# A change to a kernel

A Trainium2 kernel in raw Bass. Each change is traced through the code before it is run; then its result is given, and at the end why.

## The inputs

From the reference program:

~~~python
D_MODEL = 2048
BATCH = 1
SEQ = 512
DEPTH = 1
HEAD_DIM = 128
GDN_HEADS = 8
GDN_WIDTH = GDN_HEADS * HEAD_DIM
GDN_CONV = 4
GDN_CHUNK = 64
MOBA_HEADS = 8
MOBA_WIDTH = MOBA_HEADS * HEAD_DIM
MOBA_BLOCK = 256
MOBA_TOPK = 3
MOBA_QCHUNK = 32
ROPE_THETA = 10000.0
EPS = 1e-6
N_BRANCH = 2
SPLIT_SIZES = [3 * GDN_WIDTH, GDN_WIDTH, GDN_HEADS, GDN_HEADS,
               3 * MOBA_WIDTH, MOBA_WIDTH, N_BRANCH * D_MODEL]
SPLIT_POINTS = [int(s) for s in np.cumsum(SPLIT_SIZES)[:-1]]
IN_COLS = int(sum(SPLIT_SIZES))
kernel_name = "hybrid_gdn_moba_gated_merge"
_drawn_inputs = setup_inputs
def setup_inputs(seed: int = 0) -> dict:
    key = jax.random.key(seed)
    ks = jax.random.split(key, 14)
    f32 = jnp.float32
    x = jax.random.normal(ks[0], (BATCH, SEQ, D_MODEL), f32)
    norm_w = 1.0 + 0.02 * jax.random.normal(ks[1], (DEPTH, D_MODEL), f32)
    w_in = jax.random.normal(ks[2], (DEPTH, D_MODEL, IN_COLS), f32) * D_MODEL ** -0.5
    gdn_conv_w = jax.random.normal(ks[3], (DEPTH, GDN_CONV, 3 * GDN_WIDTH), f32) * GDN_CONV ** -0.5
    gdn_a_log = jnp.log(jax.random.uniform(ks[4], (DEPTH, GDN_HEADS), f32, 1.0, 16.0))
    dt = jnp.exp(jax.random.uniform(ks[5], (DEPTH, GDN_HEADS), f32, np.log(1e-3), np.log(1e-1)))
    gdn_dt_bias = dt + jnp.log(-jnp.expm1(-dt))
    gdn_norm_w = 1.0 + 0.02 * jax.random.normal(ks[6], (DEPTH, HEAD_DIM), f32)
    moba_q_norm_w = 1.0 + 0.02 * jax.random.normal(ks[7], (DEPTH, HEAD_DIM), f32)
    moba_k_norm_w = 1.0 + 0.02 * jax.random.normal(ks[8], (DEPTH, HEAD_DIM), f32)
    w_out_gdn = jax.random.normal(ks[9], (DEPTH, GDN_WIDTH, D_MODEL), f32) * GDN_WIDTH ** -0.5
    w_out_moba = jax.random.normal(ks[10], (DEPTH, MOBA_WIDTH, D_MODEL), f32) * MOBA_WIDTH ** -0.5
    w_o = jax.random.normal(ks[11], (DEPTH, D_MODEL, D_MODEL), f32) * D_MODEL ** -0.5
    return {"x": x, "norm_w": norm_w, "w_in": w_in, "gdn_conv_w": gdn_conv_w,
            "gdn_a_log": gdn_a_log, "gdn_dt_bias": gdn_dt_bias, "gdn_norm_w": gdn_norm_w,
            "moba_q_norm_w": moba_q_norm_w, "moba_k_norm_w": moba_k_norm_w,
            "w_out_gdn": w_out_gdn, "w_out_moba": w_out_moba, "w_o": w_o}
def setup_inputs(seed=0):
    import zlib
    import numpy as np
    out = dict(_drawn_inputs(seed))
    spreads = {}
    factors = {'norm_w': 5.157, 'gdn_norm_w': 8.0, 'moba_q_norm_w': 8.0, 'moba_k_norm_w': 8.0}
    for name, (base, spread) in spreads.items():
        noise = np.random.default_rng([zlib.crc32(name.encode()), seed]).standard_normal(out[name].shape)
        drawn = base * np.exp(spread * noise) if base else spread * noise
        out[name] = __import__('jax').numpy.asarray(drawn.astype(out[name].dtype))
    for name, factor in factors.items():
        out[name] = (out[name] * factor).astype(out[name].dtype)
    return out
~~~

## The kernel

This version passes the check below. Parts that the changes do not touch are left out, as marked.

~~~python
from contextlib import ExitStack
import numpy as np
import concourse.bass as bass
from concourse import mybir
F32 = mybir.dt.float32
F32R = mybir.dt.float32r
ALU = mybir.AluOpType
ACT = mybir.ActivationFunctionType
AX_X = mybir.AxisListType.X
P = 128
D = 2048
T = 512
NT = T // P
KT = D // P
H = 8
# ... lines 16 to 33 left out
COLS = 512
UK = 2
UNIT = UK * COLS
RINGS = 4
SLOT_A, SLOT_B, SLOT_C = range(3)
NP = 7
P11, P12, PS1, PS2, PS4, PS3, P22 = range(NP)
SOURCE = (SLOT_A, SLOT_C, SLOT_B, SLOT_B, SLOT_C, SLOT_A, SLOT_C)
PAIR = (0, 1, 2, 0, 2, 0, 1)
FRESH = (True, True, True, False, False, False, True)
G_QUADS, Y_QUADS, W_QUADS = 4, 4, 2
Y0, YB, W0 = G_QUADS, G_QUADS + 2, G_QUADS + Y_QUADS
NQ = W0 + W_QUADS
BLOCK_E, BLOCK_ROW, BLOCK_COL = (0, 2, 1, 0), (0, 0, 1, 1), (0, 1, 1, 0)
BLOCK_PRODUCT = (P12, PS4, PS3, P22)
LEAD = RINGS
def ku(q):
    return 2 if Y0 <= q < W0 else 4
def unit(q, p=0, j=0):
    return sum(NP * ku(i) for i in range(q)) + p * ku(q) + j
def ended(q, p):
    return unit(q, p, ku(q) - 1) + 1
def formed(q, i, j):
    return sum(4 * ku(b) for b in range(q)) + i * ku(q) + j + 1
def op_loads(q, j, slot, nth):
    quads = sum(j < ku(b) for b in range(q))
    before = (1, N1 // RING, 1)[slot]
    return 16 * (before + (2, 1, 3)[slot] * quads + nth + 1)
def place(n):
    for q in range(NQ):
        if n < unit(q + 1):
            p, j = divmod(n - unit(q), ku(q))
# ... lines 66 to 71 stand in the diff
           (OF_MERGED, PS1): 20, (OF_MERGED, PS3): 21, (OF_MERGED, PS2): 22, (OF_MERGED, PS4): 23}
PART_FREE = ((ended(3, P11), ended(3, P11), ended(3, P12), ended(3, P12), ended(3, PS3), ended(3, PS3), ended(3, P22)),
             (ended(3, PS1), ended(3, PS1), ended(3, PS2), ended(3, PS2), ended(3, P22), ended(5, PS1), ended(5, PS4)))
HI_AT = {unit(3, PS3, 0): (OF_A, P11), unit(3, PS3, 1): (OF_A, P12), unit(3, PS3, 2): (OF_A, PS1),
         unit(3, P22, 0): (OF_A, PS2), unit(4, P11, 0): (OF_A, PS4), unit(4, P11, 1): (OF_A, PS3),
         unit(4, P12, 1): (OF_A, P22),
         unit(4, PS4, 0): (OF_B, P11), unit(4, PS4, 1): (OF_B, P12), unit(4, PS3, 0): (OF_B, PS1),
         unit(4, PS3, 1): (OF_B, PS2), unit(4, P22, 0): (OF_B, PS4), unit(5, PS3, 0): (OF_B, PS3),
         unit(5, P22, 1): (OF_B, P22)}
(C_ID, C_TRIU, C_DMASK, C_CMASK, C_STRICT, C_M16, C_L32, C_L64) = range(8)
NCONST = 8
(HC_G, HC_CG, HC_B, HC_NB, HC_NBE, HC_KD, HC_GL) = range(7)
NHC = 7
RING = 4
R_CONV, R_GW, R_QW, R_KW = 0, 96, 97, 98
SEMS = """
 ident_loaded consts rope_loaded nw_loaded rows_loaded rows_T rows_ready
 x_loaded0 x_loaded1 x_loaded2 x_loaded3 x_rstd x_scaled_a x_scaled_b
 x_T x_hi x_lo w16_loaded w16_hi w16_lo ba_mm ba_copied ba_step hc_set sets
 raw_loaded0 raw_loaded1 raw_loaded2 raw_loaded3
 hi_ready lo_ready win_done win_evac
 hcol cgrow_mm cg_arg cg_eg cg_dt cg_dts
 conv clampd sig silu sqd sq_hi sq_lo ss_mm rn_ln rn norm
 kT_mm kdec kk_mm kkd qk_mm qkd qdec UT_mm Ln LT_mm Ud Ld X1 L32m L64m
 n1_mm L2 U2 n2_mm X2 L4 U4 n3_mm X4 L8 n4_mm X8 ma_mm Y XT mb_mm X
 vT_mm vb ks_mm vbk vn_mm vn st_mm st o_mm o_sq o_hi o_lo o_ss o_ln o_rn o_1 o_2 o_out
 zclamp zsig zs
 b_sq b_hi b_lo b_ss b_ln b_rn b_n b_cos b_sinlo b_sinhi b_rope bvT_mm bvT
# ... lines 100 to 106 stand in the diff
    xs = x[0]
    outs = out[0]
    w_in3 = w_in[0].rearrange("(k p) c -> p k c", p=P)
    wg3 = w_out_gdn[0].rearrange("(k p) c -> p k c", p=P)
    wm3 = w_out_moba[0].rearrange("(k p) c -> p k c", p=P)
    wo3 = w_o[0].rearrange("(k p) c -> p k c", p=P)
    o_dram = nc.dram_tensor("branch_outputs", (2 * H, P, T), F32, kind="Internal").ap()
    g_dram = nc.dram_tensor("gates", (G_QUADS, 4, P, 2 * COLS), F32, kind="Internal").ap()
    own_dram = nc.dram_tensor("row_sums", (4, P, 8, HALF), F32, kind="Internal").ap()
    m_dram = nc.dram_tensor("branch_a", (2, 4, P, 2 * COLS), F32, kind="Internal").ap()
    ctx = ExitStack()
    with ctx:
        def sb(name, shape, dt=F32, at=ctx):
            return at.enter_context(nc.sbuf_tensor(name, shape, dt))
        s = {n: ctx.enter_context(nc.semaphore(n)) for n in SEMS}
        bank = [ctx.enter_context(nc.psum_tensor(f"bank{i}", [P, 512], F32)) for i in range(8)]
        PJ = bank[0:2]
        G0, G1, G2 = bank[2:5]
        A0, A1, A2 = bank[5:8]
        def sb_both(name, shape, at):
            rounded = ExitStack()
            r = sb(name + "_r", shape, F32R, at=rounded)
            rounded.close()
            return sb(name, shape, at=at), r
        h_hi32, h_hi = sb_both("h_hi", [P, KT, T], ctx)
        h_lo32, h_lo = sb_both("h_lo", [P, KT, T], ctx)
        late = ExitStack()
# ... lines 134 to 138 left out
        E = [sb(f"e_block{i}", [P, 2, COLS], at=late) for i in range(3)]
# ... lines 140 to 246 left out
        def merged_hi_plane(p):
            return {P11: region(h_hi, 0, 0), P12: region(h_hi, 1, 0), PS1: S[:, 0, 0], PS2: S[:, 1, 0], PS4: S[:, 1, 1],
                    PS3: region(h_hi, 0, 1), P22: region(h_hi, 1, 1)}[p]
        def merged_lo_plane(p):
            return {P11: S[:, 2, 0], P12: S[:, 2, 1], PS1: S[:, 0, 1], PS2: region(h_lo, 0, 0), PS4: region(h_lo, 1, 0),
                    PS3: region(h_lo, 0, 1), P22: region(h_lo, 1, 1)}[p]
        def merged_f32(p):
            return {P11: region(h_lo32, 0, 0), P12: region(h_lo32, 1, 0), PS1: region(h_hi32, 1, 1),
                    PS2: region(h_lo32, 0, 0), PS4: region(h_lo32, 1, 0), PS3: region(h_lo32, 0, 1),
                    P22: region(h_lo32, 1, 1)}[p]
        def left(q, p, k, t):
# ... lines 258 to 263 left out
            if p in (PS1, PS2, PS4):
                i = (PS1, PS2, PS4).index(p)
                return sums(i, 0)[:, k, tok], sums(i, 1)[:, k, tok]
            kh, th = {P11: (0, 0), P12: (1, 0), PS3: (0, 1), P22: (1, 1)}[p]
# ... lines 268 to 284 left out
        def flat(e):
            return e[:].rearrange("p t c -> p (t c)")
# ... lines 287 to 289 left out
        e_stored = (s["e_stored0"], s["e_stored1"], s["e_stored2"])
        gate_loaded = (s["gate_loaded0"], s["gate_loaded1"])
        x_res = (s["x_res0"], s["x_res1"], s["x_res2"])
        def stored(q, i):
            return 16 * ((2 * q + 1, q + 1, q + 1, 2 * q + 2)[i])
        block = ctx.enter_context(nc.Block())
        @block.sync
        def _(sp):
# ... lines 298 to 325 left out
            sp.dma_start(alog, gdn_a_log.broadcast_to([P, H])).then_inc(s["rows_loaded"], 16)
            sp.dma_start(dtb, gdn_dt_bias.broadcast_to([P, H])).then_inc(s["rows_loaded"], 16)
            load(1, 1, w_in3[:, :, STRIPES[1][1]:STRIPES[1][1] + P])
            sp.dma_start(cst[:], consts[:, C_ID + 1:, :]).then_inc(s["consts"], 16)
            for w in range(2, RING):
                load(w, w, w_in3[:, :, STRIPES[w][1]:STRIPES[w][1] + P])
            sp.wait_ge(s["x_T"], 4 * NT)
            sp.dma_start(cossin[:], rope).then_inc(s["rope_loaded"], 16)
            for w in range(RING, NW):
                slot_free(w)
                load(w, w % RING, w_in3[:, :, STRIPES[w][1]:STRIPES[w][1] + P])
            with sp.Fori(1, H) as i:
                head_loads(i)
            def load_op(q, slot, nth, kb, cb, j):
                sp.dma_start(ops[:, slot, j, :].rearrange("p (k c) -> p k c", k=UK), right(q, kb, cb, j))\
                    .then_inc(op_loaded[slot][j], 16)
            def load_first(q):
                for j in range(ku(q)):
                    if q == 0:
                        sp.wait_ge(s["win_done"], N1 - 3 + j // 2)
                    else:
                        sp.wait_ge(s["op_lo"], unit(q - 1, PS3, min(j, ku(q - 1) - 1)) + 1)
                    load_op(q, SLOT_A, 0, 0, 0, j)
            def load_second(q):
                for j in range(ku(q)):
                    if q == 0:
                        sp.wait_ge(s["win_done"], N1 - 1 + j // 2)
# ... lines 353 to 359 stand in the diff
                    if q == 0:
                        sp.wait_ge(s["win_done"], N1 - 1 + j // 2)
# ... lines 362 to 368 stand in the diff
                    sp.wait_ge(s["t_formed"], formed(q, 0, j))
                    sp.wait_ge(s["op_lo"], unit(q, P11, j) + 1)
                    load_op(q, SLOT_A, 1, 0, 1, j)
            def load_again_c(q, nth):
                for j in range(ku(q)):
                    if nth == 1:
                        sp.wait_ge(s["op_lo"], unit(q, P12, j) + 1)
                    else:
                        sp.wait_ge(s["op_lo"], unit(q, PS4, j) + 1)
                        sp.wait_ge(s["t_formed"], formed(q, 2, j))
                    load_op(q, SLOT_C, nth, 1, 2 - nth, j)
            def load_gate(q, i):
                b = 4 * (q - Y0) + i
                if b < 2:
                    sp.wait_ge(s["t_formed"], formed(Y0 - 1, 3, 3))
                    sp.wait_ge(s["op_lo"], unit(Y0 - 1, P22, 3) + 1)
                else:
# ... lines 386 to 394 stand in the diff
                e = BLOCK_E[i]
                if i == 3:
                    sp.wait_ge(e_stored[e], stored(q - 2, 0))
                elif q == W0:
                    sp.wait_ge(s["yT_mm"], 4 + (4, 3, 2)[e])
                else:
                    sp.wait_ge(e_stored[e], stored(q - 3, (3, 2, 1)[e]))
                sp.dma_start(E[e][:], token_block(xs, q, i)).then_inc(x_res[e], 16)
            def quad_loads(q):
                if q >= W0:
                    load_x(q, 0)
                load_again_a(q)
                load_again_c(q, 1)
                if Y0 <= q < W0:
                    load_gate(q, 0)
                    load_gate(q, 1)
                if q == Y0 - 1:
                    sp.wait_ge(s["pe_unit"], ended(q, PS1))
                    sp.wait_ge(s["o_out"], 16 * H)
                    sp.dma_start(stage(0), o_dram[0:H].rearrange("k p t -> p k t")).then_inc(s["stage_a"], 16)
                if q >= W0:
                    load_x(q, 2)
                    load_x(q, 1)
                    load_x(q, 3)
                load_again_c(q, 2)
                if Y0 <= q < W0:
                    load_gate(q, 2)
# ... lines 422 to 425 left out
                if q == Y0 - 1:
                    sp.wait_ge(s["pe_unit"], ended(q, PS4))
                    sp.wait_ge(s["ob_out"], 16 * H)
                    sp.dma_start(stage(1), o_dram[H:].rearrange("k p t -> p k t")).then_inc(s["stage_b"], 16)
# ... lines 430 to 435 left out
            def load_own(i, dst, sem):
                sp.wait_ge(s["own_stored"], 16 * 4)
# ... lines 438 to 441 left out
            load_own(0, sums32(0), s["stage_a"])
# ... lines 443 to 445 left out
            load_own(1, sums32(1), s["stage_b"])
# ... lines 447 to 452 left out
        def _(pool):
# ... lines 454 to 479 left out
                pool.tensor_tensor(q4(lm[2]), q4(Ln), over(plane(C_L64)), ALU.mult).then_inc(s["L64m"], 1)
                if h is last:
                    store_own(1)
                    store_own(2)
                    store_own(3)
                pool.wait_ge(s["rope_loaded"], 16)
                for c, r in ((0, kr), (1, qr)):
                    pool.wait_ge(s["b_n"], 2 * h + c + 1)
                    pool.wait_ge(s["s_mm"], 4 * h)
                    pool.tensor_tensor(r[:], pt[:, c, :], cos, ALU.mult).then_inc(s["b_cos"], 1)
                pool.wait_ge(s["o_2"], h + 1)
                pool.dma_start(o_dram[bass.ds(h, 1)].rearrange("o p t -> p (o t)"), o1[:]).then_inc(s["o_out"], 16)
            last = H - 1
            def store_own(i):
                pool.wait_ge(s["a_step"], (3, 5, 7, 10)[i])
                pool.dma_start(own_dram[i], own).then_inc(s["own_stored"], 16)
            head(0, None)
            with pool.Fori(1, H - 1) as i:
                head(i, i - 1)
            head(last, last - 1)
            pool.wait_ge(s["ob"], H)
            pool.dma_start(o_dram[2 * H - 1], pr1[:]).then_inc(s["ob_out"], 16)
            def store_block(q, i):
                e = BLOCK_E[i]
                if q < Y0:
                    pool.wait_ge(s["g_sig"], 3 * (4 * q + i) + 3)
                    pool.dma_start(g_dram[q, i], flat(E[e])).then_inc(e_stored[e], 16)
# ... lines 507 to 513 stand in the diff
                for i in range(4):
                    store_block(q, i)
            for e in range(3):
                pool.wait_ge(e_stored[e], stored(NQ - 3, (3, 2, 1)[e]))
        @block.tensor
        def _(pe):
            def products(slot, k0, k1):
                for k in range(k0, k1):
                    c = slice(k * P, (k + 1) * P)
                    pe.matmul(PJ[slot % 2][:], w_hi[slot % 2][:, c], h_hi[:, k, :], start=(k == 0), stop=False,
                              skip_group_check=True)
                    pe.matmul(PJ[slot % 2][:], w_hi[slot % 2][:, c], h_lo[:, k, :], start=False, stop=False,
                              skip_group_check=True)
                    mm = pe.matmul(PJ[slot % 2][:], w_lo[slot][:, c], h_hi[:, k, :], start=False, stop=(k == KT - 1),
                                   skip_group_check=True)
                if k1 == KT:
                    mm.then_inc(s["win_done"], 1)
            def products_half(slot, half):
                tok = slice(half * T // 2, (half + 1) * T // 2)
                for k in range(KT):
                    c = slice(k * P, (k + 1) * P)
                    pe.matmul(PJ[slot % 2][:, tok], w_hi[slot % 2][:, c], h_hi[:, k, tok], start=(k == 0), stop=False)
                    pe.matmul(PJ[slot % 2][:, tok], w_hi[slot % 2][:, c], h_lo[:, k, tok], start=False, stop=False)
                    mm = pe.matmul(PJ[slot % 2][:, tok], w_lo[slot][:, c], h_hi[:, k, tok], start=False,
                                   stop=(k == KT - 1))
                return mm
            def window(n, slot, k0, k1):
                if k0 == 0:
# ... lines 542 to 845 left out
            def product_waits(q, p):
                if p == P11:
# ... lines 848 to 852 left out
                elif p == P12:
# ... lines 854 to 863 left out
                elif p == PS2:
# ... lines 865 to 870 left out
                    pe.wait_ge(s["c_add"], 2 * 4 * q + 2)
            def left_waits(q, p):
                if q == 0 and p in (PS1, PS2, PS4, PS3):
                    pe.wait_ge(s["a_lo"], p - 1)
                elif q in (Y0, YB, W0):
                    pe.wait_ge(s["a_lo"], 4 + NP * (Y0, YB, W0).index(q) + p + 1)
            def product_unit(q, p, j):
                n = unit(q, p, j)
                if j == 0:
                    product_waits(q, p)
                    left_waits(q, p)
                pe.wait_ge(s["op_lo"], n + 1)
                kn = UK * ku(q)
                for t in range(2):
                    if n == 0 and t == 1:
                        pe.wait_ge(s["win_evac"], N1)
                    ps = bank[2 * PAIR[p] + t]
                    for kk in range(UK):
                        k = UK * j + kk
                        c = slice(kk * COLS, (kk + 1) * COLS)
                        a_hi, a_lo = left(q, p, k, t)
                        pe.matmul(ps[:], a_hi, ring_hi[:, n % RINGS, c], start=(FRESH[p] and k == 0), stop=False,
                                  skip_group_check=True)
                        pe.matmul(ps[:], a_hi, ring_lo[:, n % RINGS, c], start=False, stop=False,
                                  skip_group_check=True)
                        mm = pe.matmul(ps[:], a_lo, ring_hi[:, n % RINGS, c], start=False, stop=(k == kn - 1),
                                       skip_group_check=True)
# ... lines 898 to 904 stand in the diff
                    for d in range(4):
                        mm = pe.transpose(bank[6 + d // 2][:, (d % 2) * HALF + t * P:(d % 2) * HALF + (t + 1) * P],
                                          e[:, t * COLS + d * P:t * COLS + (d + 1) * P], ident[:])
                mm.then_inc(s["yT_mm"], 1)
            def attention_tail(n):
                if n == 0:
                    scores(last, 0)
                elif n == 1:
                    scores(last, 1)
                elif n == 2:
                    pTs(last, 0)
                    scores(last, 2)
                elif n == 3:
                    pTs(last, 1)
                    scores(last, 3)
                elif n == 4:
                    pTs(last, 2)
                elif n == 5:
                    pTs(last, 3)
                elif n == 6:
                    pv(last)
            for n in range(N_UNITS):
                q, p, j = place(n)
                product_unit(q, p, j)
# ... lines 929 to 935 stand in the diff
            loaded = (s["raw_loaded0"], s["raw_loaded1"], s["raw_loaded2"], s["raw_loaded3"])
            act.preload_act_table_set("natural_log_exp_and_others")
            def split(n, slot, at):
                if not (isinstance(n, int) and n < 2):
                    act.wait_ge(s["win_done"], n - 1)
                act.wait_ge(loaded[slot], 16 * at)
                act.activation(w_hi[slot % 2][:], raw[slot][:], ACT.Copy).then_inc(s["hi_ready"], 1)
            def split_at(n):
                split(n, n % RING, n // RING + 1)
            def sigmoid(ap, sem, n):
                act.activation(ap, ap, ACT.Exp, scale=-1.0).then_inc(sem, 1)
                act.wait_ge(sem, n + 1)
                act.activation(ap, ap, ACT.Ln, bias=1.0).then_inc(sem, 1)
                act.wait_ge(sem, n + 2)
                act.activation(ap, ap, ACT.Exp, scale=-1.0).then_inc(sem, 1)
            def evac(h, w):
                name = STRIPES[w][0]
                act.wait_ge(s["win_done"], h * NW + w + 1)
                if not (isinstance(h, int) and h == 0):
                    if name in ("gk", "gq"):
                        act.wait_ge(s["norm"], 2 * h + w - 1)
                    elif name == "gv":
                        act.wait_ge(s["silu"], 3 * h)
                    elif name == "gz":
                        act.wait_ge(s["o_2"], h)
                    elif name == "bk":
                        act.wait_ge(s["pv_mm"], h)
# ... lines 963 to 1177 left out
            def op_hi(n):
                q, p, j = place(n)
                if n < LEAD:
                    act.wait_ge(s["ma_mm"], 3 * H)
                else:
                    act.wait_ge(s["pe_unit"], n - LEAD + 1)
                if p in (P11, P12, PS4):
                    act.wait_ge(op_loaded[SOURCE[p]][j], op_loads(q, j, SOURCE[p], (P11, P12, PS4).index(p) // 2))
                else:
                    act.wait_ge(s["t_formed"], formed(q, (PS1, PS2, PS3, P22).index(p), j))
                act.activation(ring_hi[:, n % RINGS, :], ops[:, SOURCE[p], j, :], ACT.Copy).then_inc(s["op_hi"], 1)
            head(last, last - 1)
            def copy_out(q, p):
                e = {P11: 0, PS1: 1, PS2: 2, PS3: 0}[p]
                act.wait_ge(s["pe_unit"], ended(q, p))
                if p == PS3:
                    if q < YB:
                        act.wait_ge(e_stored[0], stored(q, 0))
                    else:
                        act.wait_ge(s["yT_mm"], 4 * (q - YB) + 1)
                elif q > 0:
                    i = (3, 2, 1)[e]
                    if q - 1 < YB:
                        act.wait_ge(e_stored[e], stored(q - 1, i))
                    else:
                        act.wait_ge(s["yT_mm"], 4 * (q - 1 - YB) + i + 1)
                for t in range(2):
                    act.activation(E[e][:, t, :], bank[2 * PAIR[p] + t][:], ACT.Copy).then_inc(s["e_copy"], 1)
            def gate_sigmoid(q, i):
                b = 4 * q + i
                act.wait_ge(s["g_clamp"], b + 1)
                sigmoid(flat(E[BLOCK_E[i]]), s["g_sig"], 3 * b)
            def merged_copy(q, i):
                b = 4 * (q - YB) + i
                act.wait_ge(s["yT_mm"], b + 1)
                k = 8 * (q - YB) + 4 * BLOCK_COL[i]
# ... lines 1214 to 1218 left out
            def own_hi(p):
                src, dst = {PS1: (sums32(0), sums(0, 0)), PS2: (sums32(1), sums(1, 0)), PS4: (sums32(2), sums(2, 0)),
                            PS3: (region(h_lo32, 0, 1), region(h_hi, 0, 1))}[p]
                act.wait_ge({PS1: s["stage_a"], PS2: s["stage_b"], PS4: x_res[1], PS3: x_res[2]}[p], 16)
                if p == PS1:
                    act.wait_ge(s["o_ss"], H)
                elif p == PS2:
# ... lines 1226 to 1230 left out
                act.activation(dst, src, ACT.Copy).then_inc(s["a_hi"], 1)
            def merged_hi(p):
                if p in (P11, P12, P22):
                    act.wait_ge(s["mg_copy"], {P11: 4, P12: 12, P22: 16}[p])
                else:
                    act.wait_ge(s["a_step"], STEP_AT[OF_MERGED, p])
                if p == P22:
                    act.wait_ge(s["a_lo"], 4 + 2 * NP + 3)
                act.wait_ge(s["pe_unit"], {P11: ended(YB - 1, P11), P12: ended(W0 - 1, PS3), PS1: ended(W0 - 1, P11),
                                           PS2: ended(W0 - 1, PS1), PS4: ended(W0 - 1, PS2), PS3: ended(W0 - 1, P22),
                                           P22: ended(W0 - 1, PS4)}[p])
                act.activation(merged_hi_plane(p), merged_f32(p), ACT.Copy).then_inc(s["a_hi"], 1)
            def branch_hi(phase, p):
                b = phase - OF_A
                if p in (P11, P12, P22):
                    act.wait_ge(s["stage_a" if b == 0 else "stage_b"], 32)
                    if b == 1:
                        act.wait_ge(s["a_lo"], 4 + NP)
                    src = stage_part(b, *{P11: (0, 0), P12: (1, 0), P22: (1, 1)}[p])
                else:
                    act.wait_ge(s["a_step"], STEP_AT[phase, p])
                    src = branch_part(b, p, 1, True)
                act.wait_ge(s["pe_unit"], PART_FREE[b][p])
                act.activation(branch_part(b, p, 0), src, ACT.Copy).then_inc(s["a_hi"], 1)
            op_hi(0)
            op_hi(1)
            evac(last, 7)
            op_hi(2)
            zsig(last, 1)
            op_hi(3)
            softmax(last, 0)
            op_hi(4)
            softmax(last, 1)
            pTc(last, 0)
            op_hi(5)
            softmax(last, 2)
            pTc(last, 1)
            op_hi(6)
            softmax(last, 3)
            pTc(last, 2)
            op_hi(7)
# ... lines 1272 to 1278 stand in the diff
                op_hi(n)
                for q in range(W0):
                    for p in (P11, PS1, PS2, PS3):
                        if n == ended(q, p) + LEAD - 1:
                            copy_out(q, p)
# ... lines 1284 to 1290 stand in the diff
                if n == unit(0, PS2, 1):
                    own_hi(PS4)
                if n == unit(0, PS2, 3):
                    own_hi(PS3)
                if n in HI_AT:
                    branch_hi(*HI_AT[n])
                if n in merged_hi_at:
                    merged_hi(merged_hi_at[n])
        @block.vector
        def _(dve):
            def split(n, slot):
                dve.wait_ge(s["hi_ready"], n + 1)
                dve.tensor_tensor(w_lo[slot][:], raw[slot][:], w_hi[slot % 2][:].bitcast(F32), ALU.subtract)\
                    .then_inc(s["lo_ready"], 1)
            def columns(h):
                dve.tensor_copy(hcol[:].rearrange("p k t -> p (k t)"),
                                hc[:, bass.ds(h, 1), :, :].rearrange("p h k t -> p (h k t)")).then_inc(s["hcol"], 1)
            def cgrow(h):
                dve.wait_ge(s["cgrow_mm"], h + 1)
                dve.wait_ge(s["cg_dts"], h)
                for t in range(NT):
                    dve.scalar_tensor_tensor(dT[:, tile4(t)], G2[:, tile4(t)], hcol[:, HC_CG, t:t + 1],
                                             plane(C_DMASK), ALU.subtract, ALU.add).then_inc(s["cg_arg"], 1)
            def conv(h, c):
                name, col = (("gk", H), ("gq", 0), ("gv", 2 * H))[c]
                r, y = rawc[name], cv[name]
                dve.wait_ge(s["win_evac"], h * NW + c + 1)
                dve.wait_ge((s["ks_mm"], s["qk_mm"], s["vT_mm"])[c], (3 * h, h, h)[c])
# ... lines 1319 to 1322 left out
                for j in range(3):
                    dve.wait_ge(s["conv"], n + j + 1)
                    dve.scalar_tensor_tensor(y[:], r[:, 1 + j:1 + j + T], tap(j), y[:], ALU.mult, ALU.add)\
# ... lines 1326 to 1353 left out
            def LT(h):
# ... lines 1355 to 1360 left out
                dve.tensor_tensor(q4(xa), q4(Ud), over(ident[:]), ALU.add).then_inc(s["X1"], 1)
# ... lines 1362 to 1371 left out
            def n2(h):
# ... lines 1373 to 1375 left out
                dve.tensor_tensor(xb[:], G2[:], xa[:], ALU.add).then_inc(s["X2"], 1)
            def n3(h):
                dve.wait_ge(s["n3_mm"], h + 1)
                dve.wait_ge(s["X2"], h + 1)
                dve.tensor_tensor(xa[:], G2[:], xb[:], ALU.add).then_inc(s["X4"], 1)
            def n4(h):
                dve.wait_ge(s["n4_mm"], h + 1)
                dve.wait_ge(s["X4"], h + 1)
                dve.tensor_tensor(xb[:], G2[:], xa[:], ALU.add).then_inc(s["X8"], 1)
# ... lines 1385 to 1393 left out
            def mb(h, k):
# ... lines 1395 to 1401 left out
                dve.tensor_tensor(b[:], g, a[:], ALU.add).then_inc(s["X"], 1)
            def kS(h, t):
                dve.wait_ge(s["ks_mm"], 3 * h + t)
                dve.wait_ge(s["vb"], h + 1)
                dve.scalar_tensor_tensor(vb[:, tile4(t)], G1[:, :P], hcol[:, HC_NBE, t:t + 1], vb[:, tile4(t)],
                                         ALU.mult, ALU.add).then_inc(s["vbk"], 1)
            def state(h, t):
# ... lines 1409 to 1411 left out
                else:
                    dve.wait_ge(s["st"], 3 * h + t)
                    dve.scalar_tensor_tensor(st[t % 2][:], st[(t - 1) % 2][:], hcol[:, HC_GL, t:t + 1], G2[:, :P],
                                             ALU.mult, ALU.add).then_inc(s["st"], 1)
# ... lines 1416 to 1436 left out
            def b_norm(h, c):
# ... lines 1438 to 1452 left out
                dve.tensor_tensor(r[:], r[:], pt[:, 3, :], ALU.add).then_inc(s["b_rope"], 1)
# ... lines 1454 to 1457 left out
            def softmax_max(h, t):
                ps = (A0, A1)[t % 2]
                dve.wait_ge(s["s_mm"], 4 * h + t + 1)
                dve.tensor_tensor(ps[:, tile4(t)], ps[:, tile4(t)], plane(C_CMASK), ALU.add)\
# ... lines 1462 to 1602 left out
            def decays():
                dve.wait_ge(s["ba_mm"], 2)
                dve.wait_ge(s["rows_loaded"], 96)
                parts = A0[:, :NT * 4 * H].rearrange("p (t b c) -> p t b c", t=NT, b=2)
                dve.tensor_copy(ab, parts[:, :, 0, :]).then_inc(s["hc_set"], 1)
                dve.wait_ge(s["hc_set"], 1)
                dve.tensor_tensor(ab, ab, parts[:, :, 1, :], ALU.add).then_inc(s["hc_set"], 1)
                dve.wait_ge(s["hc_set"], 2)
                dve.tensor_scalar(ba[:, 0], ab[:, :, 0:H], LEAST, None, ALU.max).then_inc(s["ba_step"], 1)
                dve.tensor_tensor(ba[:, 1], ab[:, :, H:2 * H], dtb.unsqueeze(1).broadcast_to([P, NT, H]), ALU.add)\
                    .then_inc(s["ba_step"], 1)
                dve.wait_ge(s["ba_step"], 9)
                dve.scalar_tensor_tensor(ba[:, 3], ba[:, 1], 0.0, ba[:, 2], ALU.max, ALU.add)\
# ... lines 1616 to 1641 left out
            def a_step(n, dst, a, b, op):
                dve.wait_ge(s["a_step"], n - 1)
                dve.tensor_tensor(dst, a, b, op).then_inc(s["a_step"], 1)
            def own_step(n):
                if n == 1:
                    dve.tensor_tensor(own, a21h, a22h, ALU.add).then_inc(s["a_step"], 1)
                elif n == 2:
                    a_step(2, own, own, a21l, ALU.add)
                elif n == 3:
                    a_step(3, own, own, a22l, ALU.add)
                elif n == 4:
                    dve.wait_ge(s["own_stored"], 16)
                    a_step(4, own, own, a11h, ALU.subtract)
                elif n == 5:
                    a_step(5, own, own, a11l, ALU.subtract)
                elif n == 6:
                    dve.wait_ge(s["own_stored"], 32)
                    a_step(6, own, a12h, own, ALU.subtract)
                elif n == 7:
                    a_step(7, own, own, a12l, ALU.add)
                elif n == 8:
                    dve.wait_ge(s["own_stored"], 48)
                    a_step(8, own, a21h, a11h, ALU.subtract)
                elif n == 9:
                    a_step(9, own, own, a21l, ALU.add)
                else:
                    a_step(10, own, own, a11l, ALU.subtract)
# ... lines 1669 to 1671 left out
            def op_lo(n):
                q, p, j = place(n)
                dve.wait_ge(s["op_hi"], n + 1)
                if n < 2:
                    dve.wait_ge(s["mb_mm"], 3 * H)
                elif n < RINGS:
                    dve.wait_ge(s["o_mm"], 4 * H)
                dve.tensor_tensor(ring_lo[:, n % RINGS, :], ops[:, SOURCE[p], j, :],
                                  ring_hi[:, n % RINGS, :].bitcast(F32), ALU.subtract).then_inc(s["op_lo"], 1)
            head(last, last - 1)
            def residual(q, p):
                e, nth = {P11: (0, 1), PS1: (1, 1), PS2: (2, 1), PS3: (0, 2)}[p]
                dve.wait_ge(s["pe_unit"], ended(q, p))
                dve.wait_ge(x_res[e], 16 * ((2, 1, 1)[e] * (q - W0) + nth + (0, 1, 1)[e]))
                for t in range(2):
                    dve.tensor_tensor(E[e][:, t, :], bank[2 * PAIR[p] + t][:], E[e][:, t, :], ALU.add)\
                        .then_inc(s["e_copy"], 1)
            def block_add(q, i):
                e, p = BLOCK_E[i], BLOCK_PRODUCT[i]
                dve.wait_ge(s["pe_unit"], ended(q, p))
                dve.wait_ge(s["e_copy"], 8 * q + (2, 6, 8, 8)[i])
                for t in range(2):
                    dve.tensor_tensor(E[e][:, t, :], bank[2 * PAIR[p] + t][:], E[e][:, t, :], ALU.add)\
                        .then_inc(s["c_add"], 1)
                if q < W0:
                    dve.wait_ge(s["c_add"], 2 * (4 * q + i) + 2)
                if q < Y0:
# ... lines 1699 to 1707 stand in the diff
                dve.wait_ge(s["a_hi"], n)
                dve.tensor_tensor(dst, src, hi.bitcast(F32), ALU.subtract).then_inc(s["a_lo"], 1)
            def own_lo(p):
                hi, lo, src = {PS1: (sums(0, 0), sums(0, 1), sums32(0)), PS2: (sums(1, 0), sums(1, 1), sums32(1)),
                               PS4: (sums(2, 0), sums(2, 1), sums32(2)),
                               PS3: (region(h_hi, 0, 1), region(h_lo, 0, 1), region(h_lo32, 0, 1))}[p]
                lo_part(p - 1, lo, src, hi)
            def branch_step(phase, p):
                b = phase - OF_A
                dst, n = branch_part(b, p, 1, True), STEP_AT[phase, p]
                dve.wait_ge(s["stage_a" if b == 0 else "stage_b"], 32)
                dve.wait_ge(s["pe_unit"], PART_FREE[b][p])
                st11, st12 = stage_part(b, 0, 0), stage_part(b, 1, 0)
                st21, st22 = stage_part(b, 0, 1), stage_part(b, 1, 1)
                if p == PS1:
                    a_step(n, dst, st21, st22, ALU.add)
                elif p == PS2:
                    a_step(n, dst, branch_part(b, PS1, 1, True), st11, ALU.subtract)
                elif p == PS4:
                    a_step(n, dst, st12, branch_part(b, PS2, 1, True), ALU.subtract)
                else:
                    a_step(n, dst, st21, st11, ALU.subtract)
            def branch_lo(phase, p):
                b = phase - OF_A
                if p in (P11, P12, P22):
                    src = stage_part(b, *{P11: (0, 0), P12: (1, 0), P22: (1, 1)}[p])
                else:
                    src = branch_part(b, p, 1, True)
                lo_part(4 + NP * b + p + 1, branch_part(b, p, 1), src, branch_part(b, p, 0))
            def merged_step(n):
                a11, a12, s1 = merged_f32(P11), merged_f32(P12), merged_f32(PS1)
                a21, a22 = region(h_lo32, 0, 1), merged_f32(P22)
                if n == 19:
                    dve.wait_ge(s["mg_copy"], 14)
                    dve.wait_ge(s["pe_unit"], ended(W0 - 1, PS4))
                    a_step(19, s1[:, 4:8], a21[:, 4:8], a22[:, 4:8], ALU.add)
                elif n == 20:
                    dve.wait_ge(s["mg_copy"], 16)
                    a_step(20, s1[:, 0:4], a21[:, 0:4], a22[:, 0:4], ALU.add)
                elif n == 21:
                    a_step(21, a21, a21, a11, ALU.subtract)
                elif n == 22:
                    dve.wait_ge(s["a_hi"], 4 + 2 * NP + 1)
                    a_step(22, a11, a21, a22, ALU.add)
                else:
                    dve.wait_ge(s["a_hi"], 4 + 2 * NP + 2)
                    a_step(23, a12, a12, a11, ALU.subtract)
            def merged_lo(p):
                if p == PS1:
                    dve.wait_ge(s["pe_unit"], ended(W0 - 1, P12))
# ... lines 1758 to 1778 left out
            def forms(q, p, j):
                if p == (P12 if q == W0 else P11) and q > 0:
# ... lines 1781 to 1784 left out
                elif late and (p, j) == (PS2, 0):
# ... lines 1786 to 1788 left out
                if p == PS2:
# ... lines 1790 to 1819 left out
            branch_steps_at = {unit(3, PS3, 0): (OF_A, PS1), unit(3, PS3, 1): (OF_A, PS2),
                               unit(3, P22, 3): (OF_A, PS4), unit(4, P11, 0): (OF_A, PS3),
                               unit(4, PS2, 0): (OF_B, PS1), unit(4, PS2, 1): (OF_B, PS2),
                               unit(4, PS4, 0): (OF_B, PS4), unit(5, PS4, 1): (OF_B, PS3)}
            branch_lo_at = {unit(3, PS3, 2): (OF_A, P11), unit(3, PS3, 3): (OF_A, P12), unit(3, P22, 0): (OF_A, PS1),
                            unit(4, P11, 1): (OF_A, PS2), unit(4, P12, 0): (OF_A, PS4), unit(4, P12, 1): (OF_A, PS3),
                            unit(4, PS1, 0): (OF_A, P22),
                            unit(4, PS4, 1): (OF_B, P11), unit(4, PS3, 0): (OF_B, P12), unit(4, PS3, 1): (OF_B, PS1),
                            unit(4, P22, 0): (OF_B, PS2), unit(4, P22, 1): (OF_B, PS4), unit(5, PS3, 1): (OF_B, PS3),
                            unit(5, P22, 1): (OF_B, P22)}
            for n in range(8, N_UNITS):
                q, p, j = place(n)
                op_lo(n)
                for qb in range(NQ):
                    for pb in range(NP):
                        if n == ended(qb, pb) + LEAD - 1:
                            if qb >= W0 and pb in (P11, PS1, PS2, PS3):
                                residual(qb, pb)
                            if pb in BLOCK_PRODUCT:
                                block_add(qb, BLOCK_PRODUCT.index(pb))
                forms(q, p, j)
                if q == 0:
                    if (p, j) == (PS1, 2):
                        own_lo(PS2)
                    elif (p, j) == (PS2, 2):
                        own_lo(PS4)
                    elif (p, j) == (PS4, 0):
                        own_lo(PS3)
                if n in branch_steps_at:
# ... lines 1849 to 1855 stand in the diff
                elif n == unit(W0, P12, 1):
                    merged_step(19)
                elif n == unit(W0, P12, 2):
                    merged_step(20)
                elif n == unit(W0, P12, 3):
                    merged_lo(PS1)
                elif n == unit(W0, PS1, 0):
                    merged_step(21)
                elif n == unit(W0, PS1, 1):
                    merged_step(22)
                elif n == unit(W0, PS1, 2):
                    merged_step(23)
                elif n == unit(W0, PS1, 3):
                    merged_lo(PS2)
                elif n == unit(W0, PS2, 2):
                    merged_lo(PS4)
                elif n == unit(W0, PS4, 0):
                    merged_lo(PS3)
                elif n == unit(W0, PS4, 2):
                    merged_lo(P22)
            block_add(NQ - 1, 3)
_INS = ["x", "norm_w", "w_in", "gdn_conv_w", "gdn_a_log", "gdn_dt_bias", "gdn_norm_w", "moba_q_norm_w",
        "moba_k_norm_w", "w_out_gdn", "w_out_moba", "w_o"]
def shape_constants():
    r, c = np.arange(P)[:, None], np.arange(P)[None, :]
    cst = np.zeros((P, NCONST, P), np.float32)
    cst[:, C_ID] = r == c
    cst[:, C_TRIU] = r <= c
# ... lines 1884 to 1910 left out
~~~

## The check

Each version is built for the chip and then run in the instruction-level simulator with its race detector on. The run must end, and the outputs must be finite and agree with the reference within bounds. A version can fail by a data race, a semaphore race, a deadlock, NaN or inf, wrong values, a read of memory that it has not written, or a refusal by the build. The simulator fills memory that was never written with NaN and refuses most reads of bytes that still belong to an earlier tile. The race detector takes semaphore waits and drains, with what follows from them, as order. Queue order serves between TensorE's matmuls and transposes, except in the row-tile case below; on another engine it does not order a compute instruction's write after an earlier compute instruction's read, whatever the distance. It also counts as data races, when nothing orders them, two engines on one PSUM bank and 32-partition quadrant, reads included; two matmuls from different row tiles of one tiling mode into one bank and quadrant; and two Pool instructions in which different Q7 cores both read or both write the same 16 partitions, the cores being counted from each operand's start partition. A wait on an engine's compute instruction covers its earlier compute instructions. Most reads of SBUF or PSUM bytes last written under another tensor's name are refused, padding included.

## Change 1, to the kernel above

~~~diff
--- before.py
+++ after.py
@@ -66,6 +66,9 @@
             return q, p, j
     return NQ, 0, n - unit(NQ)
 N_UNITS = unit(NQ)
+BY_DMA = 5
+def turn_late(q, i):
+    return 2 if 4 * (q - YB) + i < BY_DMA else 0
 OWN, OF_A, OF_B, OF_MERGED = range(4)
 STEP_AT = {(OF_A, PS1): 11, (OF_A, PS2): 12, (OF_A, PS4): 13, (OF_A, PS3): 14,
            (OF_B, PS1): 15, (OF_B, PS2): 16, (OF_B, PS4): 17, (OF_B, PS3): 18,
@@ -100,7 +103,7 @@
  s_mm s_mask s_max s_nmax s_exp s_rec s_norm pT_mm pT pv_mm ob ob_out
  t_formed op_hi op_lo pe_unit e_copy c_add g_clamp g_sig y_g y_sum yT_mm mg_copy
  gate_loaded0 gate_loaded1 x_res0 x_res1 x_res2
- e_stored0 e_stored1 e_stored2 stage_a stage_b a_step own_stored a_hi a_lo
+ e_stored0 e_stored1 e_stored2 stage_a stage_b a_step own_stored part_added a_hi a_lo
 """.split()
 def hybrid_layer(nc, x, norm_w, w_in, gdn_conv_w, gdn_a_log, gdn_dt_bias, gdn_norm_w, moba_q_norm_w,
                  moba_k_norm_w, w_out_gdn, w_out_moba, w_o, consts, rope, out):
@@ -353,7 +356,7 @@
                     else:
                         sp.wait_ge(s["t_formed"], formed(q - 1, 3, min(j, ku(q - 1) - 1)))
                         if j >= ku(q - 1):
-                            sp.wait_ge(s["y_sum"], 2 * 4)
+                            sp.wait_ge(s["y_sum"], 2 * 4 - BY_DMA)
                     load_op(q, SLOT_B, 0, 0, 1, j)
             def load_third(q):
                 for j in range(ku(q)):
@@ -362,7 +365,7 @@
                     else:
                         sp.wait_ge(s["op_lo"], unit(q - 1, P22, min(j, ku(q - 1) - 1)) + 1)
                         if j >= ku(q - 1):
-                            sp.wait_ge(s["y_sum"], 2 * 4 - 1)
+                            sp.wait_ge(s["y_sum"], 2 * 4 - BY_DMA - 1)
                     load_op(q, SLOT_C, 0, 1, 0, j)
             def load_again_a(q):
                 for j in range(ku(q)):
@@ -386,9 +389,9 @@
                     sp.wait_ge(s["y_g"], b - 1)
                 sp.wait_ge(e_stored[BLOCK_E[i]], stored(q - Y0, i))
                 sp.dma_start(gate_tile(b), g_dram[q - Y0, i]).then_inc(gate_loaded[b % 2], 16)
-                if q >= YB:
-                    if b - 4 * 2 >= 2:
-                        sp.wait_ge(s["y_sum"], b - 4 * 2 - 1)
+                if q >= YB and b - 8 >= BY_DMA:
+                    if b - 8 >= BY_DMA + 2:
+                        sp.wait_ge(s["y_sum"], b - 8 - BY_DMA - 1)
                     sp.wait_ge(e_stored[BLOCK_E[i]], stored(q - 2, i))
                     sp.dma_start(part_tile(b), m_dram[q - YB, i]).then_inc(gate_loaded[b % 2], 16)
             def load_x(q, i):
@@ -507,7 +510,15 @@
                 elif q < YB:
                     pool.wait_ge(s["y_g"], 4 * (q - Y0) + i + 1)
                     pool.dma_start(m_dram[q - Y0, i], flat(E[e])).then_inc(e_stored[e], 16)
-                elif q >= W0:
+                elif q < W0:
+                    b = 4 * (q - YB) + i
+                    if b < BY_DMA:
+                        pool.wait_ge(s["y_g"], 8 + b + 1)
+                        pool.wait_ge(e_stored[e], stored(q - 2, i))
+                        if b > 0:
+                            pool.wait_ge(s["part_added"], 16 * b)
+                        pool.dma_start(flat(E[e]), m_dram[q - YB, i], accum_op=ALU.add).then_inc(s["part_added"], 16)
+                else:
                     pool.wait_ge(s["c_add"], 2 * (4 * q + i) + 2)
                     pool.dma_start(token_block(outs, q, i), E[e][:]).then_inc(e_stored[e], 16)
             for q in range(NQ):
@@ -898,7 +909,10 @@
                 mm.then_inc(s["pe_unit"], 1)
             def merged_turn(q, i):
                 b = 4 * (q - YB) + i
-                pe.wait_ge(s["y_sum"], b + 1)
+                if b < BY_DMA:
+                    pe.wait_ge(s["part_added"], 16 * (b + 1))
+                else:
+                    pe.wait_ge(s["y_sum"], b + 1 - BY_DMA)
                 pe.wait_ge(s["mg_copy"], 2 * b)
                 e = flat(E[BLOCK_E[i]])
                 for t in range(2):
@@ -929,7 +943,7 @@
                 attention_tail(n)
                 for i in range(4):
                     for qb in (YB, YB + 1):
-                        if n == ended(qb, BLOCK_PRODUCT[i]) + 2:
+                        if n == ended(qb, BLOCK_PRODUCT[i]) + 2 + turn_late(qb, i):
                             merged_turn(qb, i)
         @block.scalar
         def _(act):
@@ -1272,7 +1286,7 @@
             own_hi(PS1)
             pTc(last, 3)
             copy_out(0, P11)
-            merged_hi_at = {unit(W0 - 1, P12, 1): P11, unit(W0, P11, 3): P12, unit(W0, P12, 2): PS1,
+            merged_hi_at = {unit(W0 - 1, PS1, 1): P11, unit(W0, P11, 3): P12, unit(W0, P12, 2): PS1,
                             unit(W0, PS1, 2): PS2, unit(W0, PS2, 1): PS4, unit(W0, PS2, 3): PS3,
                             unit(W0, PS4, 1): P22}
             for n in range(8, N_UNITS):
@@ -1284,7 +1298,7 @@
                     for i in range(4):
                         if q < Y0 and n == ended(q, BLOCK_PRODUCT[i]) + LEAD + 1:
                             gate_sigmoid(q, i)
-                        if q >= YB and n == ended(q, BLOCK_PRODUCT[i]) + LEAD + 2:
+                        if q >= YB and n == ended(q, BLOCK_PRODUCT[i]) + LEAD + 2 + turn_late(q, i):
                             merged_copy(q, i)
                 if n == unit(0, PS1, 1):
                     own_hi(PS2)
@@ -1699,9 +1713,10 @@
                     dve.tensor_scalar(flat(E[e]), flat(E[e]), LEAST, None, ALU.max).then_inc(s["g_clamp"], 1)
                 elif q < W0:
                     b = 4 * (q - Y0) + i
-                    dve.wait_ge(gate_loaded[b % 2], 16 * (b // 2 + 1 + max(0, b // 2 - 3)))
+                    parts = (b - 8 - BY_DMA) // 2 + 1 if b - 8 >= BY_DMA else 0
+                    dve.wait_ge(gate_loaded[b % 2], 16 * (b // 2 + 1 + parts))
                     dve.tensor_tensor(flat(E[e]), flat(E[e]), gate_tile(b), ALU.mult).then_inc(s["y_g"], 1)
-                    if q >= YB:
+                    if b - 8 >= BY_DMA:
                         dve.wait_ge(s["y_g"], b + 1)
                         dve.tensor_tensor(flat(E[e]), flat(E[e]), part_tile(b), ALU.add).then_inc(s["y_sum"], 1)
             def lo_part(n, dst, src, hi):
@@ -1849,7 +1864,7 @@
                     branch_step(*branch_steps_at[n])
                 if n in branch_lo_at:
                     branch_lo(*branch_lo_at[n])
-                if n == unit(W0 - 1, PS1, 0):
+                if n == unit(W0 - 1, PS2, 0):
                     merged_lo(P11)
                 elif n == unit(W0, P11, 3):
                     merged_lo(P12)
~~~

### Trace

1. The diff in order:
- `BY_DMA = 5` and `turn_late(q, i)`: a shift of 2 for blocks 0..4 counted from YB.
- `part_added`: a new semaphore.
- `load_second`, `load_third`: `y_sum` thresholds 8 and 7 become 3 and 2 (ops slots B and C, j >= 2).
- `load_gate`: the part tile is loaded only for local block >= 5, with a new `y_sum` threshold.
- Pool `store_block`: for local b < 5, an accumulating DMA from `m_dram` into `E[e]`.
- `merged_turn`: waits on `part_added` or on a shifted `y_sum`; reads E, writes banks 6 and 7.
- PE loop: turns of blocks 0..4 come 2 units later.
- ACT: `merged_hi(P11)` moves from P12 to PS1 of quad 7; `merged_copy` of blocks 0..4 comes 2 units later.
- DVE `block_add`: new `gate_loaded` count, and the part addition only for local block >= 5.
- DVE: `merged_lo(P11)` moves from PS1 to PS2 of quad 7.

2. Constants. Y0=4, YB=6, W0=8, NQ=10, LEAD=4. `ku` is 4 for quads 0..3, 2 for 4..7 and 4 for 8 and 9. So `unit(4)`=112, `unit(5)`=126, `unit(6)`=140, `unit(7)`=154, `unit(8)`=168. For quad 6 `ended` gives P11 142, P12 144, PS1 146, PS2 148, PS4 150, PS3 152, P22 154. Quad 7 adds 14: P11 156, P12 158, PS4 164, PS3 166, P22 168.

3. `y_sum` thresholds. `y_sum` now rises only for local blocks 5, 6, 7, so its total is 3. `load_second` waits for 3 (block 7) and `load_third` for 2 (block 6), the same blocks as 8 and 7 named before. In `load_gate`, b=13 and 14 need no earlier part tile, and b=15 waits for `15-8-5-1` = 1, which is block 13 of the same parity. These agree.

4. `gate_loaded` counts. For b=12, parts is 0 and the wait is 16*7; even gate loads 0..12 number 7. For b=13, parts is 1: 7 gates and 1 part, 16*8. For b=14, `1//2+1` = 1: 8 gates and 1 part. For b=15, `2//2+1` = 2: 8 gates and the parts of 13 and 15. Can a later load fill an earlier count? The gate load of b waits for `y_g >= b-1`, so block b-2 has already passed its wait. The counts hold.

5. The accumulating DMA. It is issued from Pool, and the Trainium skill's page on DMA says accumulate during DMA needs the software path from GpSimd. Both sides are F32, 128 by 1024. The destination's last writer is the `y_g` multiply; Pool waits for `8+b+1`, which is that block's count. The source `m_dram` was stored in quad q-2 and `e_stored[e] >= stored(q-2,i)` covers it: quad 4 block 0 gives 16*9. Successive accumulates are serialised by `part_added >= 16*b`, so only one is in flight on that semaphore and its full 16 belongs to one DMA. The same page warns about accumulates beside other accesses of the same bytes; the next reader, `merged_turn`, waits for `16*(b+1)`. Data order closes here.

6. PE turn positions. The condition is `ended + 2 + turn_late`. Quad 6: block 0 at n=144+4=148, block 1 at 154, block 2 at 156, block 3 at 158. Quad 7: block 0 at 162, block 1 (b=5) at 164+2=166, block 2 at 168, block 3 at 170. Each turn also waits for `mg_copy >= 2*b`, so block 3 of quad 6 waits for 6.

7. ACT copy positions. The condition is `ended + LEAD + 2 + turn_late`. Quad 6: block 0 at n=144+8=152, block 1 at 158, block 2 at 160, block 3 at 162. Quad 7: block 0 at 166, then 170, 172, 174. The body of `merged_copy` is partly left out, but two increments per block is what the constants fix: eight blocks reach the 16 that `merged_step(20)` waits for, and `2*b` is the count before turn b. So `mg_copy` reaches 4 at ACT n=158 and 6 only at n=160.

8. Does anything on ACT before n=160 need the turn of block 3? `copy_out(q, p)` runs at `n == ended(q, p) + LEAD - 1`. `copy_out(6, PS3)` is at 155 and waits for `yT_mm >= 1`, given by the PE turn at 148: that one is fine. `copy_out(7, P11)` is at 156+3=159. There e=0, q-1=6 is not below YB, i=(3,2,1)[0]=3, and the line `act.wait_ge(s["yT_mm"], 4 * (q - 1 - YB) + i + 1)` asks for 4. It guards `E[0]`, which block 3 of quad 6 occupies.

9. Who gives `yT_mm` 4? Only `mm.then_inc(s["yT_mm"], 1)`, once per `merged_turn`, in PE order. The fourth is block 3's turn at PE n=158. That turn first waits for `mg_copy >= 6`, and the sixth comes from `merged_copy(6, 2)` at ACT n=160. ACT issues its stream in order and is stopped at n=159 inside `copy_out(7, P11)`. So ACT waits for PE's turn 3, and PE's turn 3 waits for ACT's n=160 work. The cycle is closed.

10. Check against a misread of positions. Could `merged_copy(6, 2)` run earlier in the iteration n=159? Its n is `152+4+2+2` = 160, and `turn_late(6, 2)` is 2 since 2 < 5. Loop nesting over q within one n makes no difference, since the two calls have different n. In the earlier code it was at 158, one unit before the `copy_out` at 159, and turn 3 was at PE n=156: ACT reached n=158 with `pe_unit` 155, then gave `mg_copy` 6, and PE could give `yT_mm` 4. The margin was one unit and the shift is two, so the cycle is new.

11. Do both engines really arrive there? PE unit 158 needs `op_lo` 159, hence `op_hi(158)`, which ACT issues before n=159. `op_hi(159)` needs `pe_unit` 156. PE's turn 2 at n=156 needs `mg_copy` 4 from ACT n=158, whose `op_hi(158)` needs of PE only `pe_unit` 155, and whose `merged_copy(6, 1)` needs `yT_mm` 2 from the turn at 154. So progress reaches exactly the two blocked waits.

12. Remaining places, briefly. `merged_hi(P11)` is now at `unit(7, PS1, 1)` = 159; it waits for `mg_copy >= 4` (ACT n=158) and comes after `copy_out` in that iteration, so it is never reached. `merged_lo(P11)` at `unit(7, PS2, 0)` = 160 waits for its `a_hi`, issued at ACT 159, which is in order. Neither breaks the cycle.

13. Weighing. Counts, accumulate order and data ownership hold. The two-unit shift puts `merged_copy(6, 2)` behind `copy_out(7, P11)` on ACT while PE's turn 3 needs the first and the second needs turn 3. This does not depend on timing, and no race was found ahead of it. The forecast is a deadlock in quad 7, around unit 158 to 159.

Verdict before the run: it deadlocks (chance of passing: 3 in 100).

### Result

The version deadlocked.

~~~text
DeadlockException: Deadlock detected!
simulate(): machine quiescent with 43 timeline(s) still parked — deadlock:
  core 0 I-4596: parked on SemWait { wait: SyncWait { sync_type: semaphore, id: 239, ant_name: Some("mg_copy"), wait_mode: sem_ge_imm, wait_value: Some(6), wait_reg: None }, receive_overhead_ns: 29 }
  core 0 I-4614: parked on DeviceAc
~~~

## Trying a fix

Steps 8 and 9 found it: I-4596, parked on `mg_copy` >= 6, matches turn 3's wait; the second entry is cut. `merged_copy(6, 2)` must precede `copy_out(7, P11)`. A one-unit shift keeps every turn late and supplies that order.

~~~diff
--- before.py
+++ after.py
@@ -69,5 +69,5 @@
 BY_DMA = 5
 def turn_late(q, i):
-    return 2 if 4 * (q - YB) + i < BY_DMA else 0
+    return 1 if 4 * (q - YB) + i < BY_DMA else 0
 OWN, OF_A, OF_B, OF_MERGED = range(4)
 STEP_AT = {(OF_A, PS1): 11, (OF_A, PS2): 12, (OF_A, PS4): 13, (OF_A, PS3): 14,
~~~

Both calls now fall at ACT n=159, and the ascending loop over `q` issues `merged_copy(6, 2)` first. `mg_copy` reaches 6, turn 3 at PE n=157 gives `yT_mm` 4, and the copy proceeds. The order within one iteration is the whole margin. The accumulating DMAs may still hide a race, and left-out waits remain a smaller risk; the printed counts otherwise agree, so a pass is likely. Chance of passing: 87 in 100.

The patched version passed the check.

The run confirms that a one-unit shift lets the check end; it was not run on a chip. The patch cures the fault and gives up one of the two units of delay. "Every turn late" is false: `turn_late` returns 0 for local blocks 5 to 7. Change 1's two-unit shift needs the move of `merged_hi(P11)`: it puts `merged_copy(6, 1)`, which brings `mg_copy` to the 4 that `merged_hi(P11)` waits for, at ACT n=158, behind the old place at n=157. With a one-unit shift both would fall at n=157, the copy first, so the patch does not need that move for this wait. Neither this move nor that of `merged_lo(P11)` was tested alone.

## Why change 1 failed

An engine whose instructions issue in order cannot reach an increment that stands behind a wait which depends on that increment through another engine. The Trainium skill's PSUM page gives ScalarE's queue as strict FIFO. Before the change `merged_copy(6, 2)` stood at n=158, one unit ahead of the `copy_out`, and this alone protected it. A chip would hang too, since the skill lists unsatisfiable semaphore waits as a cause of hangs (not run).

The trace in hindsight. The forecast was right, by the real cause, and steps 7 to 9 decided it. Step 7 took two increments per `merged_copy` from constants, the body being partly left out. Step 11 also rested on left-out `product_waits` lines when it said that progress reaches both waits; the result confirms this for the `mg_copy` one. The trace named no second fault, and the patched version showed none.

To carry over. When a change delays work on an in-order engine by some units, list each wait already placed between the old and new positions, and check whether any of them depends on the delayed work, directly or through another engine.
